# A change to a kernel

A Trainium2 kernel in raw Bass. Each change is traced through the code before it is run; then its result is given, and at the end why.

## The inputs

From the reference program:

~~~python
D_MODEL = 1024
BATCH = 1
SEQ = 256
DEPTH = 2
CHUNK = 64
Q_BLOCK = 128
HEAD_DIM = 64
HEADS_FOX = 6
HEADS_SB = 5
HEADS_DSA = 5
IDX_HEADS = 8
IDX_DIM = 64
DSA_TOPK_MAX = 256
D_FF = 4 * D_MODEL
PLE_DIM = 256
ROPE_THETA = 10000.0
LN_EPS = 1e-5
N_BRANCH = 3
NEG = -1e30
DEEPNORM_ALPHA = (2 * DEPTH) ** 0.25
DEEPNORM_BETA = (8 * DEPTH) ** -0.25
W_FOX = HEADS_FOX * HEAD_DIM
W_SB = HEADS_SB * HEAD_DIM
W_DSA = HEADS_DSA * HEAD_DIM
IN_SPLITS = (W_FOX, W_FOX, W_FOX, HEADS_FOX,
             W_SB, W_SB, W_SB,
             W_DSA, HEAD_DIM, HEAD_DIM,
             IDX_HEADS * IDX_DIM, IDX_DIM, IDX_HEADS,
             N_BRANCH * D_MODEL)
C_IN = sum(IN_SPLITS)
GRID_W = 64
CTX_LEN = 256
N_MIXERS = 4
N_MOD = 9
D_FF_2 = 2816
EPS = 1e-6
ROPE_BASE = 10000.0
ROPE_DIM = 64
NEG_INF = -1e30
MLA_HEADS = 8
MLA_Q_RANK = 512
MLA_KV_RANK = 256
MLA_NOPE = 128
MLA_ROPE = ROPE_DIM
MLA_V = 128
SWA_Q_HEADS = 16
SWA_KV_HEADS = 4
SWA_GROUP = SWA_Q_HEADS // SWA_KV_HEADS
def setup_inputs(seed=0):
    out = dict(first_inputs(seed))
    for name, value in second_inputs(seed + 1).items():
        if name != "x":
            out[name + "_2"] = value
    return out
def setup_inputs(seed=0):
    import zlib
    import numpy as np
    out = dict(_drawn_inputs(seed))
    spreads = {}
    factors = {'b_forget': 2.977,
     'mod_b_2': 2.841,
     'norm_g_2': 8.0,
     'final_norm_g_2': 2.775,
     'mla_q_norm_2': 8.0,
     'mla_kv_norm_2': 8.0,
     'swa_sink_2': 8.0}
    for name, (base, spread) in spreads.items():
        noise = np.random.default_rng([zlib.crc32(name.encode()), seed]).standard_normal(out[name].shape)
        drawn = base * np.exp(spread * noise) if base else spread * noise
        out[name] = jnp.asarray(drawn.astype(out[name].dtype))
    for name, factor in factors.items():
        out[name] = (out[name] * factor).astype(out[name].dtype)
    return out
~~~

## The kernel

This version passes the check below. Parts that the changes do not touch are left out, as marked.

~~~python
from contextlib import ExitStack
import concourse.bass as bass
import concourse.mybir as mybir
import numpy as np
F32 = mybir.dt.float32
F32R = mybir.dt.float32r
ALU = mybir.AluOpType
ACT = mybir.ActivationFunctionType
AX = mybir.AxisListType
EXP_LN_SET = 6
P = 128
D = 1024
KT = D // P
S = 256
LAYERS = 2
# ... lines 16 to 69 left out
MAIN = ([("qk", c) for c in range(10)] + [("v", c) for c in range(3)]
# ... lines 71 to 76 left out
CHUNKS1 = len(MAIN)
# ... lines 78 to 80 left out
MOD_AFTER = [6, 8, 10, 13, 16, 18, 20, 22, 24, 26, 28, 30, 32, 34, 40, 42, 44, 47]
MODS1 = len(MOD_AFTER)
MOD_TURN = (20, 32, 50)
# ... lines 84 to 158 left out
def chunk_widths():
# ... lines 160 to 163 left out
    stages = [([size[kind] for kind, _ in MAIN], LAYERS), (ffn * 2, 1), ([2048] * 3 + [KT * P] + [2048] * 9, 1),
              (ffn * 4, 1), ([2048] * 10, 1), (ffn * 2, 1)]
    flat = [w for stage, times in stages for w in stage * times] + [2048] * 2
    out, at = list(flat), 0
    for stage, times in stages:
        if times > 1:
            for x in range(2):
                out[at + len(stage) + x] = max(flat[at + len(stage) + x], flat[at + len(stage) * times + x])
        at += len(stage) * times
    return out
WIDTHS = chunk_widths()
def ring_order():
    out, n = [], {"main": 0, "mod": LAYERS * MODS1}
# ... lines 177 to 180 left out
    put(["main"] * (LAYERS * CHUNKS1))
    for unit, between in (((0, 0), 13), ((0, 1), 0), ((1, 0), 10), ((1, 1), 2)):
        put([kind for kind, _ in ffn_stream(unit)] * 2 + ["main"] * between)
    assert n["main"] == len(WIDTHS)
    return out
# ... lines 186 to 199 stand in the diff
    def did(self, sem, k=1):
        self.made[sem] = self.made.get(sem, 0) + k
        self.last = sem
        return k
    def own(self):
        return self.value(self.last, self.made[self.last])
# ... lines 206 to 233 stand in the diff
        self.used = 0
        self.at = 0
        self.last_use = [0] * len(banks)
    def awaited(self):
        return self.counts.value(self.free, self.last_use[self.at % len(self.banks)] + 1)
    def all_used(self):
        return self.counts.value(self.free, self.used + 1)
    def claim(self):
        b = self.at % len(self.banks)
        self.at += 1
        self.used += 1
        self.last_use[b] = self.used
        return self.banks[b]
    def seam(self):
        self.at = 0
        self.last_use = [self.used] * len(self.banks)
# ... lines 250 to 288 left out
for _group in (FIXED_CONSTS, PHASE1_CONSTS, PHASE2_CONSTS):
    _a = 0
    for _name, _n in _group.items():
        CONST_AT[_name] = (_a, _n)
        _a += _n
N_FIXED = sum(FIXED_CONSTS.values())
# ... lines 295 to 356 stand in the diff
        def sem(name):
            return ctx.enter_context(nc.semaphore(name))
        base = (nc.sbuf_base + 31) // 32 * 32
# ... lines 360 to 372 left out
        cols_mod = fixed("cols_mod", [P, LAYERS, 72])
# ... lines 374 to 376 left out
        mods = fixed("mods", [P, LAYERS, 144])
# ... lines 378 to 440 left out
        for (l, which), (h_off, un_off) in UNIT_OFFSETS.items():
# ... lines 442 to 481 left out
        hi_made, lo_made, chunk_used = sem("hi_made"), sem("lo_made"), sem("chunk_used")
        raw_set = sem("raw_set")
        consts_in, rows_in, x_in, c_in, bf_in, p_in, phase_in = (
            sem(n) for n in ("consts_in", "rows_in", "x_in", "c_in", "bf_in", "p_in", "phase_in"))
        d_full, d_free = sem("d_full"), sem("d_free")
        a_full, a_free = sem("a_full"), sem("a_free")
        s_full, s_free = sem("s_full"), sem("s_free")
        t_full, t_free = sem("t_full"), sem("t_free")
        v_full, v_free = sem("v_full"), sem("v_free")
        apart = sem("apart")
        v_step, a_step = sem("v_step"), sem("a_step")
        x_ready, x_hi_made, x_lo_made = sem("x_ready"), sem("x_hi_made"), sem("x_lo_made")
        inputs_ready, sum_ready, scaled = sem("inputs_ready"), sem("sum_ready"), sem("scaled")
        x_tile, tile_squared, acc_ready = sem("x_tile"), sem("tile_squared"), sem("acc_ready")
        cond_exp, cond_ready, cond_made = (sem(n) for n in ("cond_exp", "cond_ready", "cond_made"))
        mod_in, mod_full = sem("mod_in"), sem("mod_full")
        p_room, p_copied, p_hi_made, p_lo_made = (sem(n) for n in ("p_room", "p_copied", "p_hi_made", "p_lo_made"))
        roped = sem("roped")
        ff_abs, ff_log, ff_sum = sem("ff_abs"), sem("ff_log"), sem("ff_sum")
        logits_ready, exp_made, weights_ready, turned = (
            sem(n) for n in ("logits_ready", "exp_made", "weights_ready", "turned"))
        abs_ready, log_made, soft_ready, arg_ready, stick_ready = (
            sem(n) for n in ("abs_ready", "log_made", "soft_ready", "arg_ready", "stick_ready"))
        relu_used = sem("relu_used")
        o_hi_made = sem("o_hi_made")
        gate_made, gate_used = sem("gate_made"), sem("gate_used")
        m_hi_made, m_lo_made = sem("m_hi_made"), sem("m_lo_made")
        centred, squared, variance_ready, rstd_made, result_ready = (
            sem(n) for n in ("centred", "squared", "variance_ready", "rstd_made", "result_ready"))
        f_hi_made, f_lo_made = sem("f_hi_made"), sem("f_lo_made")
# ... lines 512 to 514 left out
        turn_full = sem("turn_full")
        o_full, o_free = sem("o_full"), sem("o_free")
        stored, y_copied = sem("stored"), sem("y_copied")
# ... lines 518 to 524 stand in the diff
                if kind == "main":
                    sp.wait_ge(lo_made, c.value(lo_made, k + 1 + SLOTS))
                else:
                    sp.wait_ge(mod_full, c.value(mod_full, k + 2))
            def chunk(pieces):
                s = n[0] % SLOTS
                slot_free()
                for k, (dst, src) in enumerate(pieces(raw[s])):
                    last = k == len(pieces(raw[s])) - 1
                    sp.dma_start(dst, src).then_inc(landed[s], c.did(landed[s], LANDED - 16 * k if last else 16))
# ... lines 535 to 539 left out
            sp.dma_start(cst[:, :], dram["constants"][:, 0:N_FIXED]).then_inc(consts_in, 16)
            sp.dma_start(x_tok[:, :, :], dram["x"][0].rearrange("(t p) d -> p t d", p=P)).then_inc(x_in, 16)
            rows = 0
            for l in range(LAYERS):
                for name in ("ln1_g", "ln1_b", "ln2_g", "ln2_b"):
                    sp.dma_start(rows_a[rows:rows + KT, :], dram[name][l].rearrange("(t p) -> t p", p=P)).then_inc(rows_in, 16)
                    rows += KT
            for l in range(LAYERS):
                sp.dma_start(rows_a[rows:rows + 24, :], dram["norm_g_2"][l].rearrange("a (t p) -> (a t) p", p=P)).then_inc(rows_in, 16)
                rows += 24
            sp.dma_start(rows_a[rows:rows + KT, :], dram["final_norm_g_2"].rearrange("(t p) -> t p", p=P)).then_inc(rows_in, 16)
            for l in range(LAYERS):
                sp.dma_start(rows_m[0:72, l, :], dram["mod_b_2"][l].rearrange("(t p) -> t p", p=P)).then_inc(rows_in, 16)
            sp.dma_start(rows_d[0:4, :], dram["mla_q_norm_2"][0].rearrange("(t p) -> t p", p=P)).then_inc(rows_in, 16)
            sp.dma_start(rows_d[4:6, :], dram["mla_kv_norm_2"][0].rearrange("(t p) -> t p", p=P)).then_inc(rows_in, 16)
            sp.dma_start(rows_d[6:14, :], dram["c_2"][0].rearrange("(t p) -> t p", p=P)).then_inc(rows_in, 16)
# ... lines 556 to 562 stand in the diff
                                          w_in[:, b:b + w].rearrange("(k p) n -> p k n", p=P)) for a, b, w in pieces]
                def up(b, half):
                    src, cols = ups[b], slice(512 * half, 512 * half + 512)
                    if b == 0:
                        return whole(src[:, cols], 3, 512)
                    return lambda slot: [
                        (view(slot, 3, 512)[:, 0:2, :], src[0:256, cols].rearrange("(k p) n -> p k n", p=P)),
# ... lines 570 to 576 stand in the diff
                                 ).then_inc(mod_in, c.did(mod_in, 16))
                for k, (kind, what) in enumerate(MAIN):
                    if k == 6:
                        modulation(0)
                    for j in range(1, MODS1):
                        if k == MOD_AFTER[j - 1] + SP_AHEAD:
                            modulation(j)
                    if k == 62:
                        sp.dma_start(c_tok[:, :, :], dram["ctx_2"][0].rearrange("(t p) d -> p t d", p=P)).then_inc(c_in, c.did(c_in, 16))
                    if k == 6:
                        sp.wait_ge(p_room, c.next(p_room))
                        sp.dma_start(p_tok[:, :, :], dram["p"][i, 0].rearrange("(t p) d -> p t d", p=P)).then_inc(p_in, c.did(p_in, 16))
                        sp.dma_start(bf[FF_COL:FF_COL + 6, :], dram["b_forget"][i].rearrange("(a b) -> a b", b=1)).then_inc(bf_in, c.did(bf_in, 16))
# ... lines 590 to 600 left out
                        chunk(whole(dram["w_ple"][i], 2, D))
                    elif kind == "ffin":
                        chunk(whole(dram["w_ff_in"][i][:, 256 * what:256 * what + 256], KT, 256))
# ... lines 604 to 610 stand in the diff
            def each_k(srcs, kt, heads, width):
                def pieces(slot):
                    v = slot[:, 0:kt * heads * width].rearrange("p (k h n) -> p k h n", k=kt, h=heads)
# ... lines 614 to 667 left out
            for _ in range(2):
                slot_free()
                sp.sem_inc(landed[n[0] % SLOTS], LANDED)
                n[0] += 1
            sp.wait_ge(y_copied, 1)
            sp.dma_start(out.rearrange("(t p) d -> p t d", p=P), y_tok[:, :, :]).then_inc(stored, 16)
# ... lines 674 to 680 stand in the diff
                    s, at = n[0] % SLOTS, RING_PLACE["main", n[0]]
                    act.wait_ge(landed[at % SLOTS], c.value(landed[at % SLOTS], LANDED * (at // SLOTS + 1)))
                    act.wait_ge(chunk_used, c.value(chunk_used, n[0] + 1))
                    w = slice(0, WIDTHS[n[0]])
                    act.copy(w_hi[s][:, w], raw[at % SLOTS][:, w]).then_inc(hi_made, c.did(hi_made))
# ... lines 686 to 688 left out
            def split_hi(dst, src, ready, made):
                act.wait_ge(ready, c.next(ready))
                act.wait_ge(c.last, c.own())
                do(ACT.Copy, dst, src).then_inc(made, c.did(made))
            def rstd(v, r):
                act.wait_ge(variance_ready, c.next(variance_ready))
                act.wait_ge(c.last, c.own())
                do(ACT.Ln, r, v).then_inc(a_step, c.did(a_step))
                act.wait_ge(c.last, c.own())
                do(ACT.Exp, r, r, scale=-0.5).then_inc(rstd_made, c.did(rstd_made))
            def layer_norm(g, bias):
                for k in range(KT):
                    act.wait_ge(centred, c.next(centred))
                    do(ACT.Square, sq1[:, k, :], xs[:, k, 0:S]).then_inc(squared, c.did(squared))
                rstd(t1[:, 0, 0:S], t1[:, 1, 0:S])
                for k in range(KT + 2):
                    if k < KT:
                        act.wait_ge(scaled, c.next(scaled))
                        do(ACT.Identity, x_hi[:, k, :], xs[:, k, 0:S], bias=ln_cols[:, bias, k:k + 1]).then_inc(x_hi_made, c.did(x_hi_made))
                    if k >= 2:
                        t = k - 2
                        act.wait_ge(x_lo_made, c.next(x_lo_made))
                        do(ACT.Identity, xs[:, t, 0:S], xs[:, t, 0:S], bias=ln_cols[:, bias, t:t + 1]).then_inc(x_ready, c.did(x_ready))
            a_at = [0]
            used = [0]
            def passed():
                prep(used[0] + 2)
                used[0] += 1
# ... lines 717 to 719 left out
            c.credit(a_free)
# ... lines 721 to 723 left out
            for k in range(KT):
                do(ACT.Copy, x_hi[:, k, :], xs[:, k, 0:S]).then_inc(x_hi_made, c.did(x_hi_made))
# ... lines 726 to 729 left out
            def sigmoid(o):
                act.wait_ge(c.last, c.own())
                do(ACT.Exp, o, bank[6 + a_at[0] % 2][:, :].rearrange("p (t s) -> p t s", t=2), scale=-1.0).then_inc(a_free, c.did(a_free))
                act.wait_ge(c.last, c.own())
                do(ACT.Ln, o, o, bias=one).then_inc(a_step, c.did(a_step))
# ... lines 735 to 741 stand in the diff
                    act.wait_ge(ff_abs, c.next(ff_abs))
                    fr = slice(FF_COL, FF_COL + 6)
                    act.wait_ge(c.last, c.own())
                    do(ACT.Exp, logit[1][fr, 0:S], logit[0][fr, 0:S], scale=-1.0).then_inc(a_step, c.did(a_step))
                    act.wait_ge(c.last, c.own())
                    do(ACT.Ln, logit[1][fr, 0:S], logit[1][fr, 0:S], bias=one[fr, :]).then_inc(ff_log, c.did(ff_log))
# ... lines 748 to 752 left out
                split_hi(p_hi[:, :, :], t3[:, 0, :].rearrange("p (t s) -> p t s", t=2), p_copied, p_hi_made)
# ... lines 754 to 756 left out
                for what, a in SCRIPT:
                    if what in ("score", "turn"):
                        kind, h = HEADS[a]
                    if what == "out":
                        act.wait_ge(v_full, c.next(v_full, 2))
                        for rows, x, t in out_places(a):
                            do(ACT.Copy, o_hi[rows, x, t, :], bank[3][rows, 0:S]).then_inc(o_hi_made, c.did(o_hi_made))
                    elif what == "score" and kind != "sb":
                        act.wait_ge(logits_ready, c.next(logits_ready))
                        st, L = stat[a % 3], logit[a % 3]
                        act.wait_ge(c.last, c.own())
                        do(ACT.Exp, L[:, 0:128], L[:, 0:128], bias=st[:, 2:3], scale=SCALE, accum_out=st[:, 4:5]).then_inc(exp_made, c.did(exp_made))
                        do(ACT.Exp, L[:, 128:384], L[:, 128:384], bias=st[:, 3:4], scale=SCALE,
                           accum_out=st[:, 5:6]).then_inc(exp_made, c.did(exp_made))
                    elif what == "score":
                        act.wait_ge(abs_ready, c.next(abs_ready))
                        act.wait_ge(c.last, c.own())
                        do(ACT.Exp, soft[a % 3], soft[a % 3], scale=-1.0).then_inc(a_step, c.did(a_step))
                        act.wait_ge(c.last, c.own())
                        do(ACT.Ln, soft[a % 3], soft[a % 3], bias=one).then_inc(log_made, c.did(log_made))
                    elif what == "turn" and kind == "sb":
                        act.wait_ge(arg_ready, c.next(arg_ready))
                        act.wait_ge(c.last, c.own())
                        do(ACT.Exp, turned_w[a % 2], turned_w[a % 2]).then_inc(stick_ready, c.did(stick_ready))
                    elif what == "index":
                        act.wait_ge(a_full, c.next(a_full))
                        if a >= 2:
                            act.wait_ge(relu_used, c.next(relu_used))
# ... lines 785 to 788 left out
                    elif what == "chunk":
                        kind, w = MAIN[m]
                        if kind == "gate":
                            b, col = w
                            act.wait_ge(a_full, c.next(a_full))
                            if w == (2, 0):
                                act.wait_ge(gate_used, c.next(gate_used, 4))
# ... lines 796 to 798 left out
                act.wait_ge(relu_used, c.next(relu_used, 2))
                act.wait_ge(gate_used, c.next(gate_used, 4))
                for half in range(2):
                    passed()
                    for t in range(4 * half, 4 * half + 4, 2):
                        split_hi(m_hi[:, t:t + 2, :], merged[:, t:t + 2, :], gate_used, m_hi_made)
# ... lines 805 to 809 left out
                c.next(v_full)
                passed()
                m += 1
                for k in range(4):
                    passed()
                    m += 1
                    act.wait_ge(a_full, c.next(a_full))
                    sigmoid(ple_g[:, 2 * k:2 * k + 2, :])
                    a_at[0] += 1
                for k in range(16):
                    passed()
                    m += 1
                    act.wait_ge(a_full, c.next(a_full))
                    if k >= 2:
                        act.wait_ge(f_lo_made, c.next(f_lo_made))
                    act.wait_ge(c.last, c.own())
                    do(ACT.Relu, t1[:, k % 2, :], bank[6 + a_at[0] % 2][:, :]).then_inc(a_free, c.did(a_free))
                    a_at[0] += 1
                    act.wait_ge(c.last, c.own())
                    do(ACT.Square, f_hi[:, 2 * k:2 * k + 2, :],
                       t1[:, k % 2, :].rearrange("p (t s) -> p t s", t=2)).then_inc(f_hi_made, c.did(f_hi_made))
                act.wait_ge(f_lo_made, c.next(f_lo_made, 2))
                for k in range(16):
                    passed()
                    m += 1
# ... lines 835 to 842 stand in the diff
                do(ACT.Square, acc[:, 0, 0:width] if t == 0 else sqt[:, t % 2, 0:width], xs[:, t, 0:width]).then_inc(tile_squared, c.did(tile_squared))
            def state_rms(width):
                load_exp_and_ln()
# ... lines 846 to 872 left out
            def unit_ffn(l, which, width, following=None):
# ... lines 874 to 877 left out
                for j in range(2):
                    for t in range(HT):
                        passed()
                        act.wait_ge(a_full, c.next(a_full))
                        act.wait_ge(c.last, c.own())
                        do(ACT.Silu, t1[:, t % 2, 0:width], bank[6 + a_at[0] % 2][:, 0:width]).then_inc(a_free, c.did(a_free))
# ... lines 884 to 924 left out
            def mla():
# ... lines 926 to 948 left out
                c.seen[a_full] += 2
                a_at[0] += 2
            def swa():
                c.seen[a_full] += 2
# ... lines 953 to 978 left out
            modulated(1, 2, S)
            unit_ffn(1, 1, S)
# ... lines 981 to 987 stand in the diff
                    s, r = n[0] % SLOTS, RING_PLACE["main", n[0]] % SLOTS
                    dve.wait_ge(hi_made, c.value(hi_made, n[0] + 1))
                    w = slice(0, WIDTHS[n[0]])
                    dve.tensor_tensor(w_lo[s][:, w], raw[r][:, w], w_hi[s][:, w].bitcast(F32), ALU.subtract).then_inc(lo_made, c.did(lo_made))
                    n[0] += 1
            def passed():
                prep(used[0] + 2)
                used[0] += 1
            def tt(o, a, b, op):
                return dve.tensor_tensor(o, a, b, op)
            def ts(o, a, s1, s2, op0, op1=None):
                kw = {} if op1 is None else {"op1": op1}
# ... lines 1000 to 1011 left out
            def bump(sem):
                dve.wait_ge(c.last, c.own())
                dve.sem_inc(sem, 1)
                c.made[sem] = c.made.get(sem, 0) + 1
# ... lines 1016 to 1083 left out
            def layer_norm(g, bias, meanwhile=None):
                bump(sum_ready)
                dve.wait_ge(s_full, c.next(s_full))
                b = s_bank()
                for k in range(KT):
                    if k == 0:
                        dve.wait_ge(c.last, c.own())
                    stt(xs[:, k, 0:S], b[:, 0:S], -1.0 / D, xs[:, k, 0:S], ALU.mult, ALU.add).then_inc(centred, c.did(centred))
                bump(s_free)
                if meanwhile is not None:
                    meanwhile(range(0, 2))
                dve.wait_ge(s_full, c.next(s_full))
                b = s_bank()
                variance(t1[:, 0, 0:S], b, D, LN_EPS)
                if meanwhile is not None:
# ... lines 1099 to 1101 left out
                for k in range(KT + 1):
                    if k < KT:
                        stt(xs[:, k, 0:S], xs[:, k, 0:S], ln_cols[:, g, k:k + 1], t1[:, 1, 0:S], ALU.mult, ALU.mult).then_inc(scaled, c.did(scaled))
                    if k:
                        dve.wait_ge(x_hi_made, c.next(x_hi_made))
                        stt(x_lo[:, k - 1, :], xs[:, k - 1, 0:S], ln_cols[:, bias, k - 1:k], x_hi[:, k - 1, :].bitcast(F32),
                            ALU.add, ALU.subtract).then_inc(x_lo_made, c.did(x_lo_made))
            c.seen[mod_full] = 1
            def mod_row(q):
                dve.wait_ge(mod_full, c.next(mod_full))
                b = d_bank()
                if q % MOD_GROUP:
                    dve.wait_ge(c.last, c.own())
                    tt(mod_rows[:, :], b[:, 0:256], mod_rows[:, :], ALU.add).then_inc(d_free, c.did(d_free))
                else:
                    copy(mod_rows[:, :], b[:, 0:256]).then_inc(d_free, c.did(d_free))
            def mod_columns(layer, j, step, first):
                dve.wait_ge(d_full, c.next(d_full))
                b = d_bank()
                dve.wait_ge(c.last, c.own())
                tt(mods[:, layer, bass.ds(j * (4 * step) + 4 * first, 4 * MOD_GROUP)].rearrange("p (q t c) -> p q t c", q=MOD_GROUP, c=2),
# ... lines 1123 to 1129 stand in the diff
                    passed()
                def mod(m):
                    if m in MOD_TURN:
                        layer, step, first = MOD_GROUPS1[MOD_TURN.index(m)]
                        mod_columns(layer, i, step, first)
                    if m in MOD_AFTER:
                        mod_row(MOD_AFTER.index(m))
                def up_done(w):
                    b, half = w
                    dve.wait_ge(gate_made, c.next(gate_made, 2))
                    for q in range(2):
# ... lines 1141 to 1144 left out
                        tt(g, pair(d_bank()[:, :]), g, ALU.mult).then_inc(d_free, c.did(d_free))
                        if b == 0:
                            dve.wait_ge(c.last, c.own())
                            copy(merged[:, t:t + 2, :], g).then_inc(gate_used, c.did(gate_used))
                        else:
                            dve.wait_ge(c.last, c.own())
                            tt(merged[:, t:t + 2, :], merged[:, t:t + 2, :], g, ALU.add).then_inc(gate_used, c.did(gate_used))
# ... lines 1152 to 1155 left out
                def forget(k):
                    if k == 2:
                        dve.wait_ge(bf_in, c.next(bf_in, 16))
# ... lines 1159 to 1161 left out
                        stt(logit[0][fr, 0:S], z, -1.0, z, ALU.mult, ALU.max).then_inc(ff_abs, c.did(ff_abs))
                    elif k == 3:
                        dve.wait_ge(ff_log, c.next(ff_log))
# ... lines 1165 to 1167 left out
                        dve.tensor_tensor_scan(cum, ones[fr, 0:1].to_broadcast([6, S]), w, 0.0, ALU.mult, ALU.add).then_inc(ff_sum, c.did(ff_sum))
                    elif k == 4:
                        dve.wait_ge(s_full, c.next(s_full))
# ... lines 1171 to 1336 left out
                c.seen[a_free] += 4
                for k, (full, free) in enumerate(((t_full, t_free), (v_full, v_free), (d_full, d_free), (d_full, d_free))):
                    dve.wait_ge(gate_made, c.next(gate_made))
# ... lines 1340 to 1344 left out
                dve.wait_ge(x_ready, c.next(x_ready, KT))
                dve.wait_ge(c.last, c.own())
                stt(xs[:, :, 0:S], xs[:, :, 0:S], ALPHA, ple_g[:, :, :], ALU.mult, ALU.add).then_inc(v_step, c.did(v_step))
                for k in range(16):
                    chunk_of(m)
                    dve.wait_ge(f_hi_made, c.next(f_hi_made))
                    dve.wait_ge(a_free, c.next(a_free))
# ... lines 1352 to 1356 left out
                    tt(f_lo[:, 2 * k:2 * k + 2, :], sq, f_hi[:, 2 * k:2 * k + 2, :].bitcast(F32), ALU.subtract).then_inc(f_lo_made, c.did(f_lo_made))
                    mod(m)
                    m += 1
                for k in range(16):
                    chunk_of(m)
                    if k % 2:
# ... lines 1363 to 1365 left out
                        tt(xs[:, t, 0:S], d_bank()[:, 0:S], xs[:, t, 0:S], ALU.add).then_inc(d_free, c.did(d_free))
                        add_up(t)
                    mod(m)
                    m += 1
# ... lines 1370 to 1377 stand in the diff
            ts(nsink[:, :], sink[:, :], -1.0, None, ALU.mult).then_inc(v_step, c.did(v_step))
            def add_square(t, width):
                dve.wait_ge(tile_squared, c.next(tile_squared))
# ... lines 1381 to 1383 left out
            def state_rms(width):
                s_at[0] = 0
                dve.wait_ge(s_full, c.next(s_full))
# ... lines 1387 to 1390 left out
            def residual(t, b, width, sem=d_free):
# ... lines 1392 to 1700 left out
            for t in range(2):
                for q in range(2):
                    dve.wait_ge(d_full, c.next(d_full))
                    copy(y_tok[:, t, 512 * q:512 * q + 512], d_bank()[:, :]).then_inc(d_free, c.did(d_free))
# ... lines 1705 to 1711 stand in the diff
            ra = Ring(c, bank[6:8], a_full, a_free)
            rs = Ring(c, bank[0:2], s_full, s_free)
            rt = Ring(c, bank[2:3], t_full, t_free)
            rv = Ring(c, bank[3:4], v_full, v_free)
            rings = (rd, ra, rs, rt, rv)
            def mm(o, l, r, start, stop, give=None, transpose=False):
                ins = pe.transpose(o, l, r) if transpose else pe.matmul(o, l, r, start=start, stop=stop)
                if give is not None:
                    ins.then_inc(give, c.did(give))
                elif owed[0]:
                    ins.then_inc(chunk_used, c.did(chunk_used))
                    owed[0] = False
            def flush():
                if owed[0]:
                    pe.wait_ge(rd.free, rd.awaited())
                    b = rd.claim()
                    rd.used -= 1
                    rd.at -= 1
                    rd.last_use[rd.at % 2] = rd.used
                    mm(b[:, 0:2], ident, ident[:, 0:2], True, True)
            def chunk():
                s = n[0] % SLOTS
                pe.wait_ge(lo_made, c.value(lo_made, n[0] + 1 + SLOTS))
# ... lines 1735 to 1771 left out
            def context(qs):
                if qs[0] == 0:
                    pe.wait_ge(c_in, c.next(c_in, 16))
                inputs(c_tok, qs)
            def layer_norm_sums(meanwhile=None):
                pe.wait_ge(sum_ready, c.next(sum_ready))
                pe.wait_ge(rs.free, rs.awaited())
                mm(rs.claim()[:, 0:S], ones, x_sum, True, True, s_full)
                if meanwhile is not None:
# ... lines 1781 to 1783 left out
                for k in range(KT):
                    pe.wait_ge(squared, c.next(squared))
                    mm(b[:, 0:S], ones, sq1[:, k, :], k == 0, k == KT - 1, s_full if k == KT - 1 else None)
                if meanwhile is not None:
                    meanwhile(range(2, 4))
            def as_made(o, w, x, made, give=None, per=1):
                for k, r in x:
                    if k % per == 0:
                        pe.wait_ge(made, c.next(made))
                    product(o, [t[:, k, 0:P] for t in w], r, k == 0, k == len(x) - 1, give if k == len(x) - 1 else None)
            rows_at = [0]
            def mod_product(q, w):
# ... lines 1796 to 1799 left out
                for k in range(KT):
                    strip = slice(span * (k % COL_GROUPS), span * (k % COL_GROUPS + 1))
                    mm(b[strip, 0:256], cond_st[:, at + span * k:at + span * k + span], w[:, k, :], k < COL_GROUPS, k >= KT - COL_GROUPS,
                       mod_full if k == KT - 1 else None)
                rows_at[0] = rd.used
            def mod_turn():
                pe.wait_ge(d_free, c.value(d_free, rows_at[0] + 1))
                pe.sem_inc(apart, 1)
                pe.wait_ge(rd.free, rd.awaited())
                b = rd.claim()
# ... lines 1810 to 1816 stand in the diff
                    owed[0] = True
                    if m in MOD_TURN:
                        mod_turn()
                    if m in MOD_AFTER:
                        pe.wait_ge(mod_in, c.next(mod_in, 16))
                        mod_product(MOD_AFTER.index(m), mod_slot)
                def two_tiles(w, ring, xk, give, made=None, per=1):
                    pe.wait_ge(ring.free, ring.awaited())
                    b = ring.claim()
                    if made is not None:
                        as_made(b[:, 0:S], w, xk, made, per=per)
                    for t in range(0 if made is None else 1, 2):
                        tile(b[:, S * t:S * t + S], w, P * t, None, xk, give=give if t else None)
                def up_chunk(w):
                    b, half = w
                    if half == 0:
                        pe.wait_ge(v_free, c.value(v_free, tiles_before + (3, 6, 8)[b] + 1))
# ... lines 1834 to 1848 left out
                def forget_columns():
                    pe.wait_ge(ff_sum, c.next(ff_sum))
# ... lines 1851 to 1855 left out
                    for t in range(2):
                        mm(b[:, 16 + BOTH * t:16 + BOTH * t + BOTH], qk[both, T_SK4, P * t:P * t + P], ident[both, both], True, True,
                           s_full if t else None, transpose=True)
# ... lines 1859 to 1894 left out
                for what, a in SCRIPT:
# ... lines 1896 to 1931 left out
                    elif what == "weigh_pair":
# ... lines 1933 to 1939 left out
                        for k in range(2):
                            for x, (kind, h) in enumerate(pair):
                                vcol, rows = head_place(kind, h)[3], slice(HALF * x, HALF * x + HALF)
                                wt = turned_w[(a + x) % 2]
                                cols, used = ((slice(0, 256), slice(0, 256)), (slice(128, 256), slice(256, 384)))[k]
# ... lines 1945 to 1973 left out
                pe.wait_ge(p_hi_made, c.next(p_hi_made))
                pe.wait_ge(p_lo_made, c.next(p_lo_made))
                w = parts(chunk(), 2, D)
                def ple(qs):
                    for q in qs:
                        ring, give = ((rt, t_full), (rv, v_full), (rd, d_full), (rd, d_full))[q]
# ... lines 1980 to 1987 left out
                for k in range(4):
                    two_tiles(parts(chunk(), KT, 256), ra, xk, a_full, None if k else x_lo_made)
                    done(m)
                    m += 1
                for k in range(16):
                    two_tiles(parts(chunk(), KT, 256), ra, xk, a_full)
                    done(m)
                    m += 1
                for k in range(16):
                    if k < 2:
                        pe.wait_ge(f_lo_made, c.next(f_lo_made, 8))
# ... lines 1999 to 2003 left out
                         first=(k % 2 == 0), last=(k % 2 == 1), give=d_full if k % 2 else None)
                    done(m)
# ... lines 2006 to 2012 stand in the diff
            def modulated(l, j, width):
                rs.seam()
                pe.wait_ge(acc_ready, c.next(acc_ready))
                pe.wait_ge(rs.free, rs.awaited())
                mm(rs.claim()[:, 0:width], ones, acc[:, 0, 0:width], True, True, s_full)
                made = c.seen.get(h_lo_made, 0)
                c.seen[h_lo_made] = made + KT
                return x_tiles(*h_of[l, j], KT, slice(0, width)), made
            def first_tiles(outs, w, x, made):
                for k, (_, r) in enumerate(x):
                    pe.wait_ge(h_lo_made, made + k + 1)
# ... lines 2024 to 2028 left out
            def half_sum(s):
                pe.wait_ge(acc_ready, c.next(acc_ready))
                mm(claim(rs)[:, 0:S], ones, acc[:, 0, HALVES[s]], True, True, s_full)
            def used_chunk(k):
                owed[0] = True
            def front(l, j, order, places, done=used_chunk):
                h, low = h_of[l, j]
                made = c.seen.get(h_lo_made, 0)
                c.seen[h_lo_made] = made + 2 * KT
                ws, outs = [], []
                for at, s in enumerate(order):
                    for q in range(2):
# ... lines 2041 to 2043 left out
                        for k in range(KT):
                            if q == 0:
                                pe.wait_ge(h_lo_made, made + KT * at + k + 1)
# ... lines 2047 to 2071 left out
            def unit_ffn(l, which, width):
                two = width == 2 * S
                if not two:
                    xk, made = modulated(l, 2 * which, width)
# ... lines 2076 to 2162 left out
            def mla():
# ... lines 2164 to 2176 left out
                made = c.seen[h_lo_made]
# ... lines 2178 to 2257 left out
            def swa():
                made = c.seen.get(h_lo_made, 0)
# ... lines 2260 to 2368 left out
def kernel(**inputs):
# ... lines 2370 to 2380 left out
    measured = {}
# ... lines 2382 to 2385 left out
~~~

## The check

Each version is built for the chip and then run in the instruction-level simulator with its race detector on. The run must end, and the outputs must be finite and agree with the reference within bounds. A version can fail by a data race, a semaphore race, a deadlock, NaN or inf, wrong values, a read of memory that it has not written, or a refusal by the build. The simulator fills memory that was never written with NaN and refuses most reads of bytes that still belong to an earlier tile.

## Change 1, to the kernel above

~~~diff
--- before.py
+++ after.py
@@ -186,14 +186,12 @@
 RING_ORDER = ring_order()
 RING_PLACE = {entry: at for at, entry in enumerate(RING_ORDER)}
 class Counts:
-    def __init__(self, eng, per_pass, measured):
-        self.eng, self.per_pass, self.measured = eng, per_pass, measured
+    def __init__(self, eng):
+        self.eng = eng
         self.seen, self.made = {}, {}
-        self.i = self.loop = self.last = None
+        self.last = None
     def value(self, sem, n):
-        if self.i is None:
-            return n
-        return n + self.i * self.per_pass[self.loop].get(sem.name, 0)
+        return n
     def next(self, sem, k=1):
         self.seen[sem] = self.seen.get(sem, 0) + k
         return self.value(sem, self.seen[sem])
@@ -206,28 +204,6 @@
     def credit(self, sem, k=1):
         self.eng.sem_inc(sem, k)
         self.made[sem] = self.made.get(sem, 0) + k
-    def passes(self, name, times, *rings):
-        before = dict(self.seen), dict(self.made), [r.used for r in rings]
-        for r in rings:
-            r.seam()
-        with self.eng.Fori(0, times) as i:
-            self.i, self.loop = i, name
-            yield i
-            self.i = self.loop = None
-        for r, n in zip(rings, before[2]):
-            r.seam()
-            self.note(name, r.free.name, r.used - n)
-            r.used += (times - 1) * (r.used - n)
-            r.seam()
-        for now, then in ((self.seen, before[0]), (self.made, before[1])):
-            for sem, n in now.items():
-                step = n - then.get(sem, 0)
-                if step:
-                    self.note(name, sem.name, step)
-                    now[sem] = n + (times - 1) * step
-    def note(self, name, sem, step):
-        had = self.measured.setdefault(name, {}).setdefault(sem, step)
-        assert had == step, (name, sem, had, step)
 class Ring:
     def __init__(self, counts, banks, full, free):
         self.counts, self.banks, self.full, self.free = counts, banks, full, free
@@ -295,62 +271,7 @@
 N_PHASE = sum(PHASE1_CONSTS.values())
 N_PHASE2 = sum(PHASE2_CONSTS.values()) - 512
 N_ROWS_DMA = 4 * LAYERS + LAYERS + 1 + LAYERS + 4
-PER_PASS = {'layers': {'a_free': 40,
-            'a_full': 40,
-            'a_step': 24,
-            'abs_ready': 5,
-            'arg_ready': 5,
-            'bf_in': 16,
-            'c_in': 16,
-            'centred': 16,
-            'chunk_used': 72,
-            'd_free': 70,
-            'd_full': 52,
-            'exp_made': 22,
-            'f_hi_made': 16,
-            'f_lo_made': 16,
-            'ff_abs': 1,
-            'ff_log': 1,
-            'ff_sum': 1,
-            'gate_made': 16,
-            'gate_used': 12,
-            'hi_made': 72,
-            'landed0': 3072,
-            'landed1': 3072,
-            'landed2': 3072,
-            'lo_made': 72,
-            'log_made': 5,
-            'logits_ready': 11,
-            'm_hi_made': 4,
-            'm_lo_made': 4,
-            'mod_full': 18,
-            'mod_in': 288,
-            'o_hi_made': 9,
-            'p_copied': 1,
-            'p_hi_made': 1,
-            'p_in': 16,
-            'p_lo_made': 1,
-            'p_room': 1,
-            'relu_used': 8,
-            'roped': 5,
-            'rstd_made': 2,
-            's_free': 26,
-            's_full': 26,
-            'scaled': 16,
-            'soft_ready': 5,
-            'squared': 16,
-            'stick_ready': 5,
-            'sum_ready': 2,
-            't_free': 18,
-            't_full': 18,
-            'v_free': 9,
-            'v_full': 17,
-            'v_step': 159,
-            'variance_ready': 2,
-            'weights_ready': 11,
-            'x_hi_made': 16,
-            'x_lo_made': 16,
-            'x_ready': 16}}
+PER_PASS = {}
 def build(nc, dram, out, per_pass, measured):
     ctx = ExitStack()
     with ctx:
@@ -518,7 +439,7 @@
         block = ctx.enter_context(nc.Block())
         @block.sync
         def _(sp):
-            c = Counts(sp, per_pass, measured)
+            c = Counts(sp)
             n = [0]
             def slot_free():
                 kind, k = RING_ORDER[n[0] - SLOTS] if n[0] >= SLOTS else ("main", n[0] - SLOTS)
@@ -556,7 +477,7 @@
             sp.dma_start(rows_d[14:22, :], dram["c_ctx_2"].rearrange("(t p) -> t p", p=P)).then_inc(rows_in, 16)
             sp.dma_start(phase[:, :], dram["constants"][:, N_FIXED:N_FIXED + N_PHASE]).then_inc(phase_in, 16)
             sp.wait_ge(raw_set, c.value(raw_set, 1))
-            for i in c.passes("layers", LAYERS):
+            for i in range(LAYERS):
                 w_in, ups = dram["w_in"][i], [dram[k][i] for k in ("w_up_fox", "w_up_sb", "w_up_dsa")]
                 def qkv(pieces):
                     return lambda slot: [(view(slot, KT, 256)[:, :, a:a + w],
@@ -570,7 +491,7 @@
                         (view(slot, 3, 512)[HALF * (b - 1):HALF * b, 2, :], src[256:320, cols]),
                         (view(slot, 3, 512)[HALF * (2 - b):HALF * (3 - b), 2, :], dram["constants"][0:HALF, N_FIXED + N_PHASE + N_PHASE2:])]
                 def modulation(j):
-                    sp.wait_ge(mod_full, c.value(mod_full, j + 1))
+                    sp.wait_ge(mod_full, MODS1 * i + j + 1)
                     layer, step, first = MOD_GROUPS1[j // MOD_GROUP]
                     cols = bass.ds(i * (256 * step) + 256 * (first + j % MOD_GROUP), 256)
                     sp.dma_start(mod_slot, dram["mod_w_2"][layer][:, cols].rearrange("(k p) n -> p k n", p=P)
@@ -604,7 +525,6 @@
                     else:
                         col, k2 = what
                         chunk(whole(dram["w_ff_out"][i][2048 * k2:2048 * k2 + 2048, P * col:P * col + P], 16, P))
-            n[0] += (LAYERS - 1) * CHUNKS1
             sp.wait_ge(m_lo_made, 4 * LAYERS)
             sp.dma_start(phase[:, 0:N_PHASE2], dram["constants"][:, N_FIXED + N_PHASE:N_FIXED + N_PHASE + N_PHASE2]).then_inc(phase_in, 16)
             sp.dma_start(sink[:, :], dram["swa_sink_2"][0:1, :].to_broadcast([P, SWA_H])).then_inc(phase_in, 16)
@@ -674,7 +594,7 @@
             sp.wait_ge(stored, 16)
         @block.scalar
         def _(act):
-            c = Counts(act, per_pass, measured)
+            c = Counts(act)
             n = [0]
             def prep(upto):
                 while n[0] <= upto:
@@ -735,7 +655,7 @@
                 act.wait_ge(c.last, c.own())
                 do(ACT.Exp, o, o, scale=-1.0).then_inc(gate_made, c.did(gate_made))
             c.seen[x_lo_made] = KT
-            for i in c.passes("layers", LAYERS):
+            for i in range(LAYERS):
                 a_at[0] = 0
                 m = 0
                 def forget_logs():
@@ -835,8 +755,6 @@
                 assert m == len(MAIN)
                 layer_norm(2, 3)
                 act.wait_ge(c.last, c.own())
-            n[0] += (LAYERS - 1) * CHUNKS1
-            used[0] += (LAYERS - 1) * CHUNKS1
             c.credit(turned)
             def square_tile(t, width):
                 act.wait_ge(x_tile, c.next(x_tile))
@@ -981,7 +899,7 @@
             state_rms(S)
         @block.vector
         def _(dve):
-            c = Counts(dve, per_pass, measured)
+            c = Counts(dve)
             n, used = [0], [0]
             def prep(upto):
                 while n[0] <= upto:
@@ -1123,7 +1041,7 @@
                    b[:, 0:4 * MOD_GROUP].rearrange("p (t q c) -> p q t c", t=2, c=2),
                    cols_mod[:, layer, bass.ds(j * (2 * step) + 2 * first, 2 * MOD_GROUP)].rearrange("p (q t) -> p q t", t=2).unsqueeze(3)
                    .to_broadcast([P, MOD_GROUP, 2, 2]), ALU.add).then_inc(d_free, c.did(d_free))
-            for i in c.passes("layers", LAYERS):
+            for i in range(LAYERS):
                 d_at[0] = s_at[0] = 0
                 m = 0
                 def chunk_of(m):
@@ -1370,8 +1288,6 @@
                 layer_norm(2, 3, lambda qs: inputs(1, qs))
                 dve.wait_ge(x_ready, c.next(x_ready, KT))
                 dve.wait_ge(c.last, c.own())
-            n[0] += (LAYERS - 1) * CHUNKS1
-            used[0] += (LAYERS - 1) * CHUNKS1
             c.credit(o_free)
             dve.wait_ge(phase_in, 48)
             dve.wait_ge(c.last, c.own())
@@ -1705,7 +1621,7 @@
             bump(y_copied)
         @block.tensor
         def _(pe):
-            c = Counts(pe, per_pass, measured)
+            c = Counts(pe)
             n = [0]
             owed = [False]
             rd = Ring(c, bank[4:6], d_full, d_free)
@@ -1810,7 +1726,9 @@
                 for t in range(2):
                     mm(b[:, 2 * MOD_GROUP * t:2 * MOD_GROUP * (t + 1)], mod_rows[:, P * t:P * t + P], fold, True, True,
                        d_full if t else None)
-            for i in c.passes("layers", LAYERS, *rings):
+            for i in range(LAYERS):
+                for r in rings:
+                    r.seam()
                 m = 0
                 tiles_before = rv.used
                 def done(m):
@@ -2006,7 +1924,6 @@
                     m += 1
                 flush()
                 layer_norm_sums(context)
-            n[0] += (LAYERS - 1) * CHUNKS1
             rt2 = Ring(c, bank[2:3], turn_full, turned)
             ro = Ring(c, o_banks, o_full, o_free)
             pe.wait_ge(phase_in, 48)
~~~

### Trace

**Step 1. Hunks in order.**
- `Counts`: drops `per_pass`, `measured`, `i` and `loop`; `value` returns `n`; `passes` and `note` are removed.
- `PER_PASS` becomes `{}`.
- sync block: new constructor; `for i in range(LAYERS)`; the `mod_full` wait becomes `MODS1 * i + j + 1`; the `n[0]` bump is removed.
- scalar and vector blocks: constructor, loop, and removal of the `n[0]` and `used[0]` bumps.
- tensor block: constructor, `r.seam()` on five rings at each pass start, `n[0]` bump removed. The seams that `passes` made after the loop vanish.
- No buffer, bank, tag or shape changes.

**Step 2. Do waits made through `next` keep their numbers?** The old pass 1 waited on `n + 1 * per_pass`, with `n` the value traced once. Now `self.seen[sem]` carries on. For `centred`, the old pass 0 waits were 1..16 and pass 1 gave 17..32; the new code counts 1..32. For `p_in` the values are 16, then 32. On the scalar engine `c.seen[x_lo_made] = KT` is set before the loop; pass 0 waits 9..24 and pass 1 waits 25..40, the same as 9..24 plus 16. The old exit added `(times - 1) * step` to `seen` and `made`, which is what a second trace adds. `c.seen[a_free] += 4` is relative, so it also repeats correctly.

**Step 3. Do `own()` waits hold?** `own` reads `self.made[self.last]`. At the first wait of pass 1 `last` is the last semaphore traced in pass 0, with its true count. The old trace had to name the semaphore left before the loop. Both passes now name the actual preceding increment, so the same-engine read-after-write waits, which the Trainium skill's VectorE page says are needed, point at the direct producer.

**Step 4. Which absolute values pass through `value` inside the loop?** These would be off by a pass unless their argument grows.
- `modulation`: the old value is `j + 1 + 18 * i`. The new `MODS1 * i + j + 1` gives 1..18, then 19..36. The list `MOD_AFTER` has 18 entries, and PER_PASS had `'mod_full': 18`. Equal.
- `slot_free`: `RING_ORDER[n[0] - SLOTS]` with SLOTS 3 (landed0..2). At n=0 the kind is main, k=-3, wait 1. At n=72, k=69, wait 73, formerly 1+72. At n=143, wait 144, formerly 72+72. Equal.
- `landed`: LANDED is 3072/24 = 128. Chunk 72 has `at // SLOTS` 24, so the wait is 128*25 = 3200, formerly 128+3072. Equal.
- - `chunk_used` and `hi_made` use `n[0] + 1`, and `lo_made` uses `n[0] + 1 + SLOTS`, with `n[0]` now running on.
- `v_free`: `tiles_before = rv.used` is taken at each pass start; it is 9 greater in pass 1, matching `'v_free': 9`.
- `rows_at[0] = rd.used` is cumulative, 70 greater in pass 1.

Some loop lines are left out, and any absolute value in them cannot be read here.

**Step 5. Do the removed bumps leave the chunk counters right?** Each engine handles 72 chunks a pass. The sync `n[0]` ends at 144, formerly 72+72. `used[0]` ends at 144 on both splitting engines. `prep(used[0] + 2)` at the last call, used=143, goes up to chunk 145. Formerly the trace reached 73, and adding 72 gave the same next chunk, 146. The tensor `n[0]` also reaches 144.

**Step 6. Which widths do chunks 72, 73, 144 and 145 get?** Formerly the traced chunks 72 and 73 served as 144 and 145 too, which is why `chunk_widths` takes a maximum. Now 72 and 73 use that maximum, at least their own width. Any excess columns are older bytes of `raw`, as in the old pass 0, and the wait on `landed` stands before the read. Chunks 144 and 145 use their own `flat` width, so the converted part covers what their load fills. `ring_order` puts 144 main entries first, so `RING_PLACE["main", 144]` follows the same rule as later chunks.

**Step 7. What does the missing final seam do to bank choice?** The old code left `at = 0`; now it stays at the pass count. The claims per pass were asserted equal to the free counts: rd 70, ra 40, rs 26, rt 18, rv 9. The two-bank rings have even counts, so `at % 2` is 0; the single-bank rings ignore it. `flush` rolls back `at` and `used` together, so they stay level. The vector counters `d_at` and `s_at`, and the scalar `a_at`, were reset each pass before and still are. Producer and consumer therefore name the same bank after the loop, unless an unseen line seams a ring mid-pass.

**Step 8. Does the missing seam weaken a wait into a race?** After the loop rd has used = 140. The old `last_use` was 140 for both banks, so the first wait was 141. Now bank 4 holds 139, unless `flush` raised it, and the wait can be 140. The semaphore starts with one credit, so 140 means 139 frees, which covers the last use of bank 4. The visible `d_free` increments come from the vector engine in queue order. The bank 5 claim then waits 141. These are the ordinary mid-pass waits. For `rs`, `modulated` begins with its own `rs.seam()`; otherwise the same arithmetic holds with 52. The `ra` wait is similar with 80, its visible frees coming from the scalar engine. `rt2` opens bank 2 on its own semaphore with the same first wait as before, since a seam emits nothing. A one-bank `rt` has `last_use` equal to `used` either way.

**Step 9. Are pass-start seams equal?** At i=0 the call happens as in `passes`. At i=1, used=70 for rd gives a first wait of 71, formerly 1+70. Equal.

**Step 10. Is an integer `i` legal everywhere it is used?** `dram["w_in"][i]` and `dram["p"][i, 0]` are plain indexing, like `dram[name][l]` elsewhere. `bass.ds(i * (256 * step) + ..., 256)` becomes a constant start. The `mods` and `cols_mod` slices become constant in the same way. Whether `bass.ds` accepts an integer start is not shown, but it is a start and size pair, and nothing visible demands a register.

**Step 11. Does bookkeeping refuse the build?** `measured` stays `{}` and `PER_PASS` is `{}`, so a comparison between them would hold. The lines after `measured = {}` are left out. PER_PASS had only a `layers` entry, and all four visible `passes` calls are replaced, so no orphan use is visible. Every visible `Counts(` call takes one argument.

**Step 12. Could removing the loop lose an ordering?** `passes` wrapped `self.eng.Fori` per engine, with no explicit cross-engine barrier in its body. Cross-pass reuse of `p_tok`, `mod_slot` and `c_tok` rests on the semaphores; `p_room` and `mod_full` keep their values. The reader of `c_tok` keeps its `c_in` count, 16 then 32.

**Step 13. Weighing.** Every absolute value listed in step 4 matches the old loop. The riskiest new access is the tensor engine's first write to bank 4 after the loop, with a wait that may be one lower. It is closed by `self.counts.value(self.free, self.last_use[self.at % len(self.banks)] + 1)` together with the even count of 70. Leftover doubt lies in unseen lines. The forecast is that the version passes.

Verdict before the run: it passes the check (chance of passing: 90 in 100).

### Result

The version passed the check. It also gave the right result on a Trainium2 chip.

## Why change 1 passed

A near version failed with a data race:

~~~text
RaceCondition: Single-core race (core 0)
WRITE(xs_58) without proper synchronization with prior op READ(xs_58) which is PE instruction #4092, but this WRITE is only synchronized with PE instructions through #4043. The current op is SDMA packets on HWDGE queue of SP (qSPDynamicHW) engines 0,1,2,3,4,5,6,7,8,9,10,11,12,13,14,15 (#155 on engine 0).
Prior Instruction I-14725 :  PE Matmult wait:S[d_free]>=82 out=[dt.float32@bank5_set:[[512, 32], [1, 256]]] in=[dt.float32@xs_58_set+256:[[4096, 128], [1, 256]], dt.float32@cond_st_67_set+10:[[266, 128], [1, 32]]] start_tensor_calc=True stop_tensor_calc=False tile_size=(128, 32) tile_position=(0, 0)  update:S[chunk_used]++1
[cut]
~~~

From that version to this one:

~~~diff
--- before.py
+++ after.py
@@ -492,5 +492,5 @@
                         (view(slot, 3, 512)[HALF * (2 - b):HALF * (3 - b), 2, :], dram["constants"][0:HALF, N_FIXED + N_PHASE + N_PHASE2:])]
                 def modulation(j):
-                    sp.wait_ge(mod_full, c.value(mod_full, j + 1))
+                    sp.wait_ge(mod_full, MODS1 * i + j + 1)
                     layer, step, first = MOD_GROUPS1[j // MOD_GROUP]
                     cols = bass.ds(i * (256 * step) + 256 * (first + j % MOD_GROUP), 256)
~~~

With `value` reduced to `return n`, any absolute wait inside the loop loses its pass offset. Waits through `next` survive because `seen` keeps growing. Ring and chunk waits survive because `used` and `n[0]` keep growing. The argument `j + 1` does not grow, so it was the weakest place.

This version waits for `MODS1 * i + j + 1`: 1..18 in pass 0 and 19..36 in pass 1. These are the values that `value` formed before from `'mod_full': 18`. The wait of 1 in pass 0 comes before the first load, and the vector block's `c.seen[mod_full] = 1` also counts one increment ahead of the products. Each later wait covers the tensor engine's previous `mod_full` increment, on the last matmul that reads `mod_slot`, before the next load overwrites it.

The near version kept `c.value(mod_full, j + 1)`. Its pass 1 waits of 1..18 were already met, so the SP queue could refill the slot early. The message shows that: an SP DMA writes `xs_58` unordered with a PE matmul that reads 256 columns at `xs_58_set+256` against `cond_st_67_set`. The operands match `mod_product` with `mod_slot`. The definition of `mod_slot` is left out, but the repair changes only the wait in front of the load into `mod_slot`, and with it the race on `xs_58` is gone.

The deciding rule comes from the code and the message: a refill of a slot that another engine reads, with no explicit cross-engine barrier between, must wait for a count that is reached only when the last reader of the slot's previous load has finished. In the kernel before the change, `n + self.i * self.per_pass[...]` protected the same line.

The trace in hindsight. The forecast was right. Step 4 decided it, by computing 1..18 then 19..36 for `modulation`. Step 8 ("After the loop rd has used = 140") and step 9 ("used=70 for rd") assume no claims before the loop, and those lines are left out; the relative argument holds for any starting count. Step 13 names the bank 4 write as riskiest, while the near run points to `mod_slot`. The pass settles step 10's doubt about `bass.ds` with an integer and step 11's about `measured`.

To carry over. When a hardware loop with per-pass semaphore offsets is unrolled in Python, list each wait whose argument is an absolute number, not a running counter, and check that its second-pass value is still the one formed before, with the pass offset.
